# A change to a kernel

A Trainium2 kernel in raw Bass. Each change is traced through the code before it is run; then its result is given, and at the end why.

## The inputs

From the reference program:

~~~python
D_MODEL = 2048
BATCH = 1
SEQ = 256
DEPTH = 2
CHUNK = 64
EXPAND = 2
D_INNER = EXPAND * D_MODEL
HEAD_DIM = 128
N_HEADS = D_INNER // HEAD_DIM
N_LEFT_CHUNKS = 8
BAND = (N_LEFT_CHUNKS + 1) * CHUNK
REL_CLIP = 256
N_REL = 2 * REL_CLIP + 1
Q_BLOCK = 128
N_A_LAYERS = DEPTH // 2
N_B_LAYERS = DEPTH - N_A_LAYERS
EPS = 1e-6
NEG_INF = -1e30
N_META = 16
D_MIX = D_MODEL
CONV_W = D_MIX // 4
CONV_K = 31
HEAD_DIM_2 = 64
N_HEADS_2 = (D_MIX // 2) // HEAD_DIM_2
N_KV = 4
GROUP = N_HEADS_2 // N_KV
ATT_W = N_HEADS_2 * HEAD_DIM_2
KV_W = N_KV * HEAD_DIM_2
WINDOW = 128
BLOCK = 128
ROT_DIM = HEAD_DIM_2 // 4
ROPE_THETA = 500000.0
LRU_W = D_MIX // 4
LRU_HEADS = 8
LRU_HEAD_DIM = LRU_W // LRU_HEADS
LRU_CONV_K = 4
LRU_C = 8.0
IN_WIDTHS = (CONV_W, CONV_W, CONV_W,
             ATT_W, KV_W, KV_W, ATT_W,
             LRU_W, LRU_W)
IN_TOTAL = sum(IN_WIDTHS)
OUT_IN = CONV_W + ATT_W + LRU_W
LN_EPS = 1e-5
DEEPNORM_ALPHA = (2.0 * DEPTH) ** 0.25
NEG_INF_2 = -1e30
def setup_inputs(seed=0):
    out = dict(first_inputs(seed))
    for name, value in second_inputs(seed + 1).items():
        if name != "x":
            out[name + "_2"] = value
    return out
def setup_inputs(seed=0):
    import zlib
    import numpy as np
    out = dict(_drawn_inputs(seed))
    spreads = {}
    factors = {'a_norm': 8.0,
     'a_rel_bias': 8.0,
     'kv_norm': 8.0,
     'f_w': 2.912,
     'b_norm': 8.0,
     'final_norm': 2.888,
     'ln_in_g_2': 2.863,
     'conv_dw_b_2': 8.0,
     'conv_ln_g_2': 52.633,
     'conv_ln_b_2': 52.553,
     'conv_pw_b_2': 38.531,
     'attn_sinks_2': 48.367,
     'lru_conv_b_2': 8.0,
     'lru_ba_2': 200.0,
     'lru_bx_2': 64.0,
     'ln_in_b_2': 4.008}
    for name, (base, spread) in spreads.items():
        noise = np.random.default_rng([zlib.crc32(name.encode()), seed]).standard_normal(out[name].shape)
        drawn = base * np.exp(spread * noise) if base else spread * noise
        out[name] = __import__('jax').numpy.asarray(drawn.astype(out[name].dtype))
    for name, factor in factors.items():
        out[name] = (out[name] * factor).astype(out[name].dtype)
    return out
~~~

## The kernel

This version passes the check below. Parts that the changes do not touch are left out, as marked.

~~~python
from contextlib import ExitStack
import concourse.bass as bass
from concourse import mybir
import numpy as np
F32 = mybir.dt.float32
F32R = mybir.dt.float32r
ALU = mybir.AluOpType
ACT = mybir.ActivationFunctionType
AX_X = mybir.AxisListType.X
P = 128
D = 2048
KT = D // P
S = 256
META = 16
T = S + META
# ... lines 16 to 19 left out
PIECES = 4
PK = KT // PIECES
# ... lines 22 to 33 left out
DEPTH = 2
HD = 64
# ... lines 36 to 39 left out
TAPS = 31
CT = 4
COL = {"val": 0, "glu": 512, "c_gate": 1024, "q": 1536, "k": 2560, "v": 2816, "a_gate": 3072, "r_x": 4096,
       "r_gate": 4608}
U_VAL, U_K, U_V, U_Q, U_RX, U_CGATE, U_AGATE, U_LRU, U_RGATE, U_PW, U_OUT, UNITS_2 = 0, 4, 5, 6, 10, 12, 14, 18, 19, 21, 22, 30
O_LRU, O_RGATE, O_PW, O_OUT, OUTPUTS_2 = 18, 22, 24, 28, 36
TAPS_DURING = (4, 4, 2, 2, 1, 1, 3, 3, 3, 3, 2, 2)
LAYER_VECTORS = ["ln_post_g", "ln_post_b", "conv_dw_b", "conv_ln_g", "conv_ln_b", "conv_pw_b", "lru_conv_b", "lru_ba",
# ... lines 48 to 50 left out
VEC_ROWS = 80
CONV_ROWS = TAPS * CT
# ... lines 53 to 57 left out
def shape_constants():
# ... lines 59 to 61 left out
    parts["ident"] = (q == k).astype(np.float32)
# ... lines 63 to 95 left out
    at, columns = {}, 0
    for name, a in parts.items():
        at[name] = (columns, a.shape[1])
        columns += a.shape[1]
# ... lines 100 to 125 left out
def build_program(nc, io, const_at):
    with ExitStack() as ctx:
# ... lines 128 to 135 left out
        x_res = sb("x_res", [P, KT, T])
        scratch = sb("scratch", [P, 17730])
# ... lines 138 to 141 left out
        ps_s = ctx.enter_context(nc.psum_tensor("ps_s", [P, 2, 512], F32))
        ps_t = ctx.enter_context(nc.psum_tensor("ps_t", [P, 2, 512], F32))
        cum_dram = nc.dram_tensor("cumulative_log_forget", (HEADS, S), F32).ap()
        ident, ones = consts[:, 0:P], consts[:, P:2 * P]
        x1 = x_res[:, :, META:T]
# ... lines 147 to 170 left out
        before = p_t.rearrange("p a b -> p (a b)")
# ... lines 172 to 182 left out
        val, a_gates = slots[:, 0:4, :], slots[:, 0:8, :]
        att = slots[:, 8:16, :]
        k_spread = slots[:, 16:20, :]
        c_gates, r_gates = slots[:, 20:24, :], slots[:, 24:28, :]
        rows_in = scratch[:, 24 * T:24 * T + 2 * P].rearrange("p (a b) -> p a b", a=2)
# ... lines 188 to 211 left out
        vec = two.take(VEC_ROWS)
        taps = two.take(TAPS * CT)
        lru_c8 = two.take(2, CT)
        small = two.take(4, CT)
# ... lines 216 to 227 left out
        in_hi, in_lo, y_hi, y_lo = (operand[:, n * KT * T:(n + 1) * KT * T].rearrange("p (k n) -> p k n", n=T)
# ... lines 229 to 234 left out
        proj_free = sem("proj_free")
# ... lines 236 to 288 left out
        rows_landed = sem("rows_landed")
        rows_turned = sem("rows_turned")
# ... lines 291 to 300 left out
        affine_act = sem("affine_act")
        affine_scaled = sem("affine_scaled")
        affine_pool = sem("affine_pool")
        in_hi_ready = sem("in_hi_ready")
        in_split = sem("in_split")
# ... lines 306 to 332 left out
        gate_tanh = sem("gate_tanh")
        gate_used = sem("gate_used")
        y_ready = sem("y_ready")
        y_hi_ready = sem("y_hi_ready")
        y_split = sem("y_split")
        exp_lam_in = sem("exp_lam_in")
        exp_lam = sem("exp_lam")
# ... lines 340 to 345 left out
        rc_tap = sem("rc_tap")
# ... lines 347 to 362 left out
        def _(sp):
            def load_unit(unit, w, row0, column):
                for s in range(PIECES):
                    sp.wait_ge(pieces_split, unit * PIECES + s + 1)
                    rows = w[row0 + s * PK * P:row0 + (s + 1) * PK * P, :]
                    src = rows.rearrange("(k p) n -> p k n", p=P)[:, :, bass.ds(column, UNIT_N)]
# ... lines 369 to 372 left out
            for dst, name in ((consts[:, 0:P], "ident"), (consts[:, P:2 * P], "ones"), (tri, "tri"),
# ... lines 374 to 425 left out
            def load_rows(unit, w, row0, column, first=0):
                for s in range(PIECES):
                    sp.wait_ge(pieces_split, unit * PIECES + s + 1)
                    rows = w[bass.ds(row0 + (s + first) % PIECES * PK * P, PK * P), :]
                    src = rows.rearrange("(k p) n -> p k n", p=P)[:, :, bass.ds(column, UNIT_N)]
                    sp.dma_start(w_raw[:, s], src).then_inc(raw_landed[s], 16)
            with sp.Fori(0, DEPTH) as l:
                u0 = UNIT_2 + UNITS_2 * l
                sp.wait_ge(affine_act, 4 * l + 4)
                sp.wait_ge(affine_pool, 4 * l + 4)
                sp.dma_start(rows_in[0:VEC_ROWS, 0, :], io["layer_rows"][bass.ds(l, 1)].rearrange("a r p -> (a r) p"))\
                  .then_inc(rows_landed, 16)
                sp.dma_start(rows_in[0:CONV_ROWS, 1, :], io["conv_rows"][bass.ds(l, 1)].rearrange("a r p -> (a r) p"))\
                  .then_inc(rows_landed, 16)
                sp.dma_start(sinks, io["attn_sinks_2"][bass.ds(l, 1), :].to_broadcast([P, HEADS_2]))\
                  .then_inc(rows_landed, 16)
# ... lines 442 to 460 left out
                with sp.Fori(0, OUT_N) as j:
                    load_rows(u0 + U_OUT + j, w_out, l * D, j * UNIT_N, first=1)
# ... lines 463 to 470 left out
        def _(pool):
            pool.wait_ge(consts_in, 16 * (5 + len(VECTORS) + 3))
            for phase in phases:
                if phase == "B":
                    pool.wait_ge(cum_copied, 1)
                with pool.Fori(0, PAIRS) as i:
# ... lines 477 to 487 left out
                    else:
                        for t, cols, keys in ((0, slice(0, P), P), (1, slice(P, 384), S)):
# ... lines 490 to 504 left out
            def affine_half(n, g, b):
                for c in range(4):
                    pool.wait_ge(ln_scaled, 4 * n + c + 1)
                    rows = slice(4 * c + 2, 4 * c + 4)
                    over_rows = [a[:, rows].unsqueeze(2).to_broadcast([P, 2, T]) for a in (g, b)]
                    pool.tensor_tensor(x_res[:, rows, :], x_res[:, rows, :], over_rows[0], ALU.mult).then_inc(affine_scaled, 1)
                    pool.wait_ge(affine_scaled, 4 * n + c + 1)
                    pool.tensor_tensor(x_res[:, rows, :], x_res[:, rows, :], over_rows[1], ALU.add).then_inc(affine_pool, 1)
# ... lines 513 to 517 left out
            with pool.Fori(0, DEPTH) as l:
                def divide_by_sums(i):
                    pool.wait_ge(recip_2_ready, PAIRS_2 * l + i + 1)
                    for rows, dst, part_sums, width in ((P, s2[:, :, 0:144], sums_2[:, 0, :], 144),
                                                        (P, s2[:, :, 146:418], sums_2[:, 1, :], T),
                                                        (META, sm[0:META, :, 0:META], sums_2[0:META, 2, :], META)):
                        m = pool.tensor_tensor(dst, dst, part_sums.unsqueeze(2).to_broadcast([rows, 2, width]), ALU.mult)
                    m.then_inc(p_2_ready, 1)
                with pool.Fori(0, 3) as i:
                    divide_by_sums(i)
                pool.wait_ge(proj_free, OUTPUT_2 + OUTPUTS_2 * l + U_RX + 1 + 3)
                def tap_of(column):
                    return vec[:, column:column + CT].unsqueeze(2).to_broadcast([P, CT, T])
                w = VEC["lru_conv_w"]
                pool.tensor_tensor(rc, r_pad[:, :, 0:T], tap_of(w), ALU.mult).then_inc(rc_tap, 1)
                pool.wait_ge(rc_tap, 8 * l + 1)
                pool.tensor_tensor(rc, rc, tap_of(VEC["lru_conv_b"]), ALU.add).then_inc(rc_tap, 1)
                for j in range(1, 4):
# ... lines 536 to 545 stand in the diff
        def _(act):
            act.sem_inc(s_added, 1)
            act.sem_inc(o_2_taken, 1)
            def split_hi(unit, s):
                piece = unit * PIECES + s
                act.wait_ge(raw_landed[s], 16 * unit + 16)
                act.wait_ge(pieces_used, piece + 1)
                act.activation(w_hi[:, s], w_raw[:, s], ACT.Copy).then_inc(hi_ready, 1)
            def copy_half(last_unit, output, bank):
                act.wait_ge(pieces_used, PIECES * (last_unit + 2))
                act.wait_ge(proj_free, output + 2)
                act.activation(part, proj[:, 2 * bank:2 * bank + 2, S:512], ACT.Copy).then_inc(half_copied, 1)
# ... lines 558 to 560 left out
            def h_his(vector, dst, pairs):
                for pair_of_tiles in pairs:
                    for k in (2 * pair_of_tiles, 2 * pair_of_tiles + 1):
                        m = act.activation(dst[:, k, 0:S], x1[:, k, :], ACT.Identity, scale=gain(vector, k))
                    m.then_inc(h_hi, 1)
            act.wait_ge(consts_in, 16 * (5 + len(VECTORS) + 3))
            act.activation(fw_hi[:], fw, ACT.Copy).then_inc(fw_hi_ready, 1)
# ... lines 568 to 577 left out
            def gated_hi(og0, c):
                act.wait_ge(og_done, og0 + 2 * c + 3)
                act.activation(gated[:, 4 * c:4 * c + 4, 0:S], og[:, 4 * c:4 * c + 4, :], ACT.Copy).then_inc(og_hi, 1)
            def pair(phase, i, last):
# ... lines 582 to 593 left out
                for h in range(2):
                    for t, (a, b) in enumerate(((0, P), (P, 384))):
                        act.activation(scores[:, h, a:b], scores[:, h, a:b], ACT.Exp, bias=row_max[:, t, h:h + 1],
# ... lines 597 to 604 left out
                act.activation(p_t, ps_t[:, :, 0:384], ACT.Copy).then_inc(pt_ready, 1)
# ... lines 606 to 611 left out
            for phase in phases:
# ... lines 613 to 616 left out
                if phase == "B":
                    h_his("b_norm", h_q, range(4, 8))
                    act.wait_ge(gate_exp_in, 1)
                    act.activation(gate_t, gate_u, ACT.Exp, scale=-1.0).then_inc(gate_exp, 1)
# ... lines 621 to 658 left out
                    split_hi(u + 2, s)
                out_update(phase, j, 1, last=True)
            root_of(2)
            def layer_norm(n, g, b):
                act.wait_ge(ln_summed, n + 1)
                act.activation(ln_mu, ps_t[:, 0, 0:T], ACT.Copy, scale=1.0 / D).then_inc(ln_mu_ready, 1)
                for c in range(4):
                    act.wait_ge(centred, 4 * n + c + 1)
                    if c >= 2:
                        act.wait_ge(ln_sq_used, 4 * n + c - 1)
# ... lines 669 to 679 stand in the diff
                act.wait_ge(pieces_used, PIECES * (unit + 2))
                act.wait_ge(proj_free, output + 2)
                act.activation(dst, proj[:, 2 * bank:2 * bank + 2, 0:T], ACT.Copy, scale=scale).then_inc(proj_free, 1)
            def hi_of(dst, src):
                act.activation(dst, src, ACT.Copy).then_inc(y_hi_ready, 1)
# ... lines 685 to 699 stand in the diff
                act.wait_ge(conv_in, l + 1)
                for j in range(4, 10):
                    for s in range(PIECES):
                        split_hi(u0 + j + 1, s)
                    dst = k_raw if j == U_K else v_raw if j == U_V else slots[:, 8 + 2 * (j - U_Q):10 + 2 * (j - U_Q), :]
                    copy_output(u0 + j, o0 + j, j % 2, dst)
                def exponentials(n):
                    act.wait_ge(neg_max_ready, n + 1)
                    for h in range(2):
                        act.activation(s2[:, h, 0:145], s2[:, h, 0:145], ACT.Exp, bias=neg_max[:, 0, h:h + 1],
                                       accum_out=sums_2[:, 0, h:h + 1])
                        act.activation(s2[:, h, 145:418], s2[:, h, 145:418], ACT.Exp, bias=neg_max[:, 1, h:h + 1],
                                       accum_out=sums_2[:, 1, h:h + 1])
                        m = act.activation(sm[0:META, h, :], sm[0:META, h, :], ACT.Exp, bias=neg_max[0:META, 2, h:h + 1],
                                           accum_out=sums_2[0:META, 2, h:h + 1])
                    m.then_inc(exp_2_done, 1)
                def split_part_hi(unit, s, shape):
                    act.wait_ge(raw_landed[s], 16 * unit + 16)
                    act.wait_ge(pieces_used, unit * PIECES + s + 1)
                    act.activation(part_of(w_hi, s, shape), part_of(w_raw, s, shape), ACT.Copy).then_inc(hi_ready, 1)
                def copy_turned(i):
                    act.wait_ge(turned_2, PAIRS_2 * l + i + 1)
                    act.activation(pt2, ps_t[:, :, 0:384], ACT.Copy).then_inc(pt2_ready, 1)
                def copy_head_outputs(i):
                    act.wait_ge(o_2_done, PAIRS_2 * l + i + 1)
                    act.activation(att[:, i, :], ps_t[:, 0, 0:T], ACT.Copy).then_inc(o_2_taken, 1)
                for i in range(PAIRS_2):
                    j = U_RX + i
                    u, o = u0 + j, o0 + j
                    if i == 7:
                        act.wait_ge(c_summed, l + 1)
                        act.wait_ge(rc_tap, 8 * l + 8)
                        act.activation(c_stat[:, 0, :], ps_s[:, 0, 0:T], ACT.Copy, scale=1.0 / CONV_D).then_inc(c_mu_ready, 1)
                    split_next = split_hi if i < 7 else lambda unit, s: split_part_hi(unit, s, "tile")
# ... lines 734 to 740 left out
                    if i == 5:
                        act.wait_ge(rc_tap, 8 * l + 8)
# ... lines 743 to 748 left out
                    if i < 2:
                        copy_output(u, o, i % 2, r_pad[:, 2 * i:2 * i + 2, 3:3 + T])
                    elif i < 4:
                        copy_output(u, o, i % 2, c_gates[:, 2 * i - 4:2 * i - 2, :], 0.5)
                    else:
                        if i == 4:
                            act.wait_ge(rc_tap, 8 * l + 8)
                        copy_output(u, o, i % 2, a_gates[:, 2 * i - 8:2 * i - 6, :], 0.5)
                def gate_tanhs(count, src):
                    if count:
                        act.wait_ge(gate_used, 5 * l + count)
                    act.activation(tanh_2, src, ACT.Tanh).then_inc(gate_tanh, 1)
                for t in range(CT):
                    split_hi(u0 + U_RGATE, t)
                    act.wait_ge(proj_free, o0 + O_LRU + t + 2)
# ... lines 764 to 766 left out
                    act.activation(lru_i[:, t, :], proj[:, 2 * bank + 1, 0:T], ACT.Sigmoid,
                                   bias=vec[:, VEC["lru_bx"] + t:VEC["lru_bx"] + t + 1]).then_inc(proj_free, 1)
                u, o = u0 + U_RGATE, o0 + O_RGATE
# ... lines 770 to 777 left out
                gate_tanhs(0, conv)
                act.wait_ge(lru_c_ready, l + 1)
                act.wait_ge(proj_free, o0 + O_LRU + 3 + 3)
                act.wait_ge(lru_ix, l + 1)
                for t in range(CT):
                    act.activation(lru_a[:, t, :], lru_r[:, t, :], ACT.Exp, scale=lru_c8[:, 1, t:t + 1])
                    m = act.activation(lru_t[:, t, :], lru_r[:, t, :], ACT.Tanh, scale=lru_c8[:, 0, t:t + 1])
                m.then_inc(lru_act, 1)
                split_hi(u + 1, 3)
                copy_output(u, o, 0, r_gates[:, 0:2, :], 0.5)
                split_part_hi(u + 2, 0, "columns")
                act.wait_ge(gate_used, 5 * l + 1)
                hi_of(y_hi[:, 12:16, :], conv)
                gate_tanhs(1, a_gates[:, 0:4, :])
# ... lines 792 to 814 stand in the diff
                hi_of(y_hi[:, 12:16, :], conv)
                with act.Fori(0, OUT_N) as j:
                    for s in range(PIECES):
                        split_hi(u0 + U_OUT + 1 + j, s)
                layer_norm(l + 1, vec[:, 0:KT], vec[:, KT:2 * KT])
            for c in range(4):
                act.wait_ge(rows_turned_out, 2 * c + 2)
                act.activation(out_rows[:, 1, c * 512:(c + 1) * 512], proj[:, (2 * c + 1) % 4, :], ACT.Copy)\
                   .then_inc(copied_out_act, 1)
        @block.tensor
        def _(pe):
            pe.sem_inc(pieces_used, PIECES)
            def multiply(unit, bank, rhs, first=True, last=True, chunk_wait=None):
                for s in range(PIECES):
# ... lines 829 to 831 left out
                    for kk in range(PK):
                        k = s * PK + kk
                        for t in range(2):
                            cols = slice(t * P, (t + 1) * P)
# ... lines 836 to 850 left out
            pe.transpose(ps_s[:, 0, 0:len(VECTORS) * KT], vec_rows[0:len(VECTORS) * KT, :],
                         ident[0:len(VECTORS) * KT, 0:len(VECTORS) * KT]).then_inc(vec_turned, 1)
            pe.wait_ge(x_landed, 16)
            for j in range(KT // 2):
                if j >= 4:
                    pe.wait_ge(x_copied, j - 3)
                for kk in range(2):
                    for t in range(2):
                        k = 2 * j + kk
                        m = pe.transpose(proj[:, j % 4, kk * S + t * P:kk * S + (t + 1) * P],
                                         x_in[:, t, k * P:(k + 1) * P], ident)
                m.then_inc(x_turned, 1)
            def pair(phase, i, last):
# ... lines 864 to 867 left out
                pe.wait_ge(proj_free, output + 2)
                multiply(unit + 1, 1, other)
                pe.wait_ge(proj_free, output + 3)
# ... lines 871 to 880 left out
                for h in range(2):
                    for c in range(3):
                        pe.transpose(ps_t[:, h, c * P:(c + 1) * P], scores[:, h, (0, P, 2 * P)[c]:(0, P, 2 * P)[c] + P], ident)
                    for t in range(2):
                        m = pe.transpose(ps_s[:, h, t * P:(t + 1) * P], v_t[:, h, t * P:(t + 1) * P], ident)
                m.then_inc(turned, 1)
                if not last:
                    pe.wait_ge(proj_free, output + 5)
# ... lines 889 to 918 left out
            for phase in phases:
# ... lines 920 to 925 left out
                pe.wait_ge(proj_free, OUTPUT0[phase] + 1)
# ... lines 927 to 936 left out
                def halves(j, bank, peeled=False):
                    unit = UNIT0[phase] + UNITS_ATT + 2 * j
                    pe.wait_ge(proj_free, OUTPUT0[phase] + UNITS_ATT + j + 1)
# ... lines 940 to 944 left out
                    wait = (lambda s: pe.wait_ge(og_split, 8 * r + 4 + s + 1)) if peeled else None
                    multiply(unit + 1, bank, gated[:, KT:2 * KT], first=False, chunk_wait=wait)
# ... lines 947 to 953 left out
            for k in range(KT):
                m = pe.transpose(ps_s[:, 0, k * META:(k + 1) * META], meta_in[:, k * P:(k + 1) * P], ident[0:META, 0:META])
# ... lines 956 to 971 left out
            def multiply_piece(unit, bank, s, hi, lo, chunk_wait=None):
# ... lines 973 to 975 left out
                for kk in range(PK):
                    k = s * PK + kk
                    for t in range(2):
                        m = products(bank, t, s, kk, slice(t * P, (t + 1) * P), hi[:, k, :], lo[:, k, :], k == 0, k == KT - 1)
                m.then_inc(pieces_used, 1)
            def multiply_2(unit, output, bank, hi, lo, chunk_wait=None, after=()):
                pe.wait_ge(proj_free, output + 1)
                for s in range(PIECES):
                    multiply_piece(unit, bank, s, hi, lo, chunk_wait)
                    for piece, work, *arguments in after:
                        if piece == s:
                            work(*arguments)
# ... lines 988 to 1000 stand in the diff
                def spread_keys(r):
                    pe.wait_ge(proj_free, o0 + U_K + 3)
                    if r == 1:
                        pe.wait_ge(k_spread_ready, KV_HEADS * l + 2)
                    for e, banks in ((0, ps_s), (1, ps_t)):
                        for turned_side in range(2):
                            m = pe.matmul(banks[:, turned_side, 0:T], spread[:, 2 * e + turned_side, :], k_raw[:, r, :],
                                          start=True, stop=True)
                        m.then_inc(kv_turned, 1)
                def turn_values():
                    pe.wait_ge(k_spread_ready, KV_HEADS * l + 4)
                    pe.wait_ge(proj_free, o0 + U_V + 3)
                    for t in range(2):
                        pe.transpose(ps_s[0:META, 0, t * P:(t + 1) * P], v_raw[:, t, 0:META], ident)
                        for r in range(2):
                            m = pe.transpose(ps_t[:, r, t * P:(t + 1) * P], v_raw[:, t, META + r * P:META + (r + 1) * P], ident)
                    m.then_inc(v_turned, 1)
                def exchange_queries(r, banks):
                    pe.wait_ge(proj_free, o0 + U_Q + r + 3)
# ... lines 1020 to 1023 left out
                    for e in range(2):
                        m = pe.matmul(banks[:, e, 0:T], perm, att[:, 2 * r + e, :], start=True, stop=True)
                    m.then_inc(q_turned, 1)
                multiply_2(u0 + U_Q, o0 + U_Q, 0, in_hi, in_lo, after=((1, spread_keys, 0),))
                multiply_2(u0 + U_Q + 1, o0 + U_Q + 1, 1, in_hi, in_lo, after=((1, spread_keys, 1),))
                multiply_2(u0 + U_Q + 2, o0 + U_Q + 2, 0, in_hi, in_lo,
                           after=((0, turn_values), (2, exchange_queries, 0, ps_s)))
                multiply_2(u0 + U_Q + 3, o0 + U_Q + 3, 1, in_hi, in_lo,
                           after=((0, exchange_queries, 1, ps_t), (2, exchange_queries, 2, ps_s)))
                def score(i):
# ... lines 1034 to 1037 left out
                    for h in range(2):
                        rows = slice(HD * h, HD * h + HD)
                        q, k = att[rows, i, :], k_spread[rows, i // 2, :]
# ... lines 1041 to 1044 left out
                def turn_probabilities(i, bank, output_before):
                    pe.wait_ge(p_2_ready, PAIRS_2 * l + i + 1)
                    pe.wait_ge(o_2_taken, PAIRS_2 * l + i + 1)
                    pe.wait_ge(proj_free, output_before + 3)
                    for h in range(2):
                        pe.transpose(ps_t[:, h, 0:P], s2[:, h, META:144], ident)
                        pe.transpose(ps_t[:, h, P:2 * P], s2[:, h, 162:290], ident)
                        pe.transpose(ps_t[:, h, 2 * P:3 * P], s2[:, h, 290:418], ident)
                        out = proj[0:META, 2 * bank + h, :]
                        pe.transpose(out[:, 0:META], sm[0:META, h, 0:META], ident[0:META, 0:META])
                        pe.transpose(out[:, META:144], s2[:, h, 0:META], ident)
                        m = pe.transpose(out[:, 144:T], s2[:, h, 146:162], ident)
                    m.then_inc(turned_2, 1)
                def head_values(i):
                    pe.wait_ge(pt2_ready, PAIRS_2 * l + i + 1)
                    pe.wait_ge(ptm_ready, PAIRS_2 * l + i + 1)
                    values_of = slice(HD * (i // 2), HD * (i // 2) + HD)
# ... lines 1062 to 1073 left out
                for i in range(PAIRS_2):
# ... lines 1075 to 1077 left out
                    else:
                        extra = [(0, turn_probabilities, i - 1, (i + 1) % 2, o0 + j - 1), (0, score, i), (1, head_values, i - 1)]
# ... lines 1080 to 1083 left out
                    multiply_2(u0 + j, o0 + j, i % 2, in_hi, in_lo, after=extra)
                u, o = u0 + U_LRU, o0 + O_LRU
                pe.wait_ge(y_split, 6 * l + 1)
                for s in range(PIECES):
                    pe.wait_ge(pieces_split, u * PIECES + s + 1 + PIECES)
                    pe.wait_ge(proj_free, o + s + 1)
                    for gate_side in range(2):
                        m = products(s % 2, gate_side, s, 0, slice(gate_side * P, (gate_side + 1) * P),
                                     y_hi[:, 8 + s, :], y_lo[:, 8 + s, :], True, True)
                    m.then_inc(pieces_used, 1)
                multiply_2(u0 + U_RGATE, o0 + O_RGATE, 0, in_hi, in_lo,
                           after=((0, turn_probabilities, 7, 1, o0 + O_LRU + 3), (1, head_values, 7)))
                multiply_2(u0 + U_RGATE + 1, o0 + O_RGATE + 1, 1, in_hi, in_lo)
                u, o = u0 + U_PW, o0 + O_PW
                pe.wait_ge(y_split, 6 * l + 2)
                for s in range(PIECES):
                    pe.wait_ge(pieces_split, u * PIECES + s + 1 + PIECES)
                    pe.wait_ge(proj_free, o + s + 1)
                    for kk in range(CT):
                        m = products(s % 2, 0, s, kk, slice(0, P), y_hi[:, 12 + kk, :], y_lo[:, 12 + kk, :],
# ... lines 1104 to 1106 left out
                multiply_2(u0 + U_OUT, o0 + O_OUT, 0, y_hi, y_lo, lambda s: pe.wait_ge(y_split, 6 * l + splits[s]))
                with pe.Fori(0, (OUT_N - 2) // 2) as m3:
                    for jj in range(2):
                        j = 2 * m3 + 1 + jj
                        multiply_2(u0 + U_OUT + j, o0 + O_OUT + j, (1 + jj) % 2, y_hi, y_lo)
                multiply_2(u0 + U_OUT + OUT_N - 1, o0 + O_OUT + OUT_N - 1, 1, y_hi, y_lo)
                layer_norm_sums(l + 1, OUT_N * l + OUT_N + 1)
            for c in range(4):
                pe.wait_ge(affine_act, 4 * DEPTH + c + 1)
                pe.wait_ge(affine_pool, 4 * DEPTH + c + 1)
                for t in range(2):
# ... lines 1118 to 1120 left out
                    for kk in range(4):
                        m = pe.transpose(proj[:, bank, kk * P:(kk + 1) * P],
                                         x_res[:, 4 * c + kk, META + t * P:META + (t + 1) * P], ident)
                    m.then_inc(rows_turned_out, 1)
        @block.vector
        def _(dve):
            step = Steps(dve, dve_step)
            dve.sem_inc(pieces_split, PIECES)
            dve.sem_inc(proj_free, 2)
            dve.sem_inc(og_done, 1)
            dve.sem_inc(bias_ready, 1)
            def split_lo(unit, s):
                dve.wait_ge(hi_ready, unit * PIECES + s + 1)
                dve.tensor_tensor(w_lo[:, s], w_raw[:, s], w_hi[:, s].bitcast(F32), ALU.subtract).then_inc(pieces_split, 1)
            def take_output(output, bank, dst):
                dve.wait_ge(half_copied, output + 1)
                dve.tensor_tensor(dst, proj[:, 2 * bank:2 * bank + 2, 0:S], part, ALU.add).then_inc(proj_free, 1)
            def take_scaled(output, bank, dst, scale=1.0):
                take_output(output, bank, dst)
                dve.wait_ge(proj_free, output + 3)
                dve.scalar_tensor_tensor(dst, dst, scale, rstd.unsqueeze(1).to_broadcast([P, 2, S]), ALU.mult, ALU.mult)\
# ... lines 1142 to 1155 left out
            def h_los(first, vector, dst, pairs):
                for pair_of_tiles in pairs:
                    dve.wait_ge(h_hi, first + pair_of_tiles + 1)
                    for k in (2 * pair_of_tiles, 2 * pair_of_tiles + 1):
                        m = dve.scalar_tensor_tensor(dst[:, k, S:512], x1[:, k, :], gain(vector, k),
                                                     dst[:, k, 0:S].bitcast(F32), ALU.mult, ALU.subtract)
# ... lines 1162 to 1168 left out
            dve.tensor_tensor(fw_lo[:], fw, fw_hi[:].bitcast(F32), ALU.subtract).then_inc(fw_split, 1)
            for s in range(PIECES):
                split_lo(0, s)
# ... lines 1172 to 1188 left out
            def gated_lo(r, c):
                dve.wait_ge(og_hi, 8 * r + c + 1)
                chunk = slice(4 * c, 4 * c + 4)
                dve.tensor_tensor(gated[:, chunk, S:512], og[:, chunk, :], gated[:, chunk, 0:S].bitcast(F32), ALU.subtract)\
                   .then_inc(og_split, 1)
            def pair(phase, i, last):
# ... lines 1195 to 1197 left out
                for s in range(PIECES):
                    split_lo(unit + 2, s)
                take_scaled(output + 1, 1, k_t)
                for s in range(PIECES):
                    split_lo(unit + 3, s)
# ... lines 1203 to 1206 left out
                split_lo(unit + 4, 0)
# ... lines 1208 to 1212 left out
                split_lo(unit + 4, 1)
# ... lines 1214 to 1220 left out
                split_lo(unit + 4, 2)
                split_lo(unit + 4, 3)
# ... lines 1223 to 1225 left out
                take_scaled(output + 3, 1, g_t, scale=0.5)
                dve.wait_ge(turned, n + 1)
                dve.tensor_copy(v_tok, ps_s[:, :, 0:S]).then_inc(v_tok_ready, 1)
                if not last:
                    split_lo(unit + 5, 0)
                dve.wait_ge(tanh_done, n + 1)
                dve.scalar_tensor_tensor(tanh_g, tanh_g, 1.0, g_t, ALU.add, ALU.mult).then_inc(silu_ready, 1)
                if not last:
                    for s in range(1, PIECES):
                        split_lo(unit + 5, s)
                    take_scaled(output + 4, 0, q_t, scale=SCALE)
# ... lines 1237 to 1263 left out
            for phase in phases:
# ... lines 1265 to 1277 left out
                for s in range(PIECES):
                    split_lo(UNIT0[phase] + 1, s)
                if phase == "B":
                    copy_sums()
                take_scaled(OUTPUT0[phase], 0, q_t, scale=SCALE)
# ... lines 1283 to 1287 left out
                for c in range(8):
                    if 1 <= c < 7:
                        gated_lo(r, c + 1)
                    split_lo(unit + 1 + c // 4, c % 4)
                def out_update(j, bank, last=False):
                    output = OUTPUT0[phase] + UNITS_ATT + j
                    take_output(output, bank, v_t)
                    dve.wait_ge(proj_free, output + 3)
# ... lines 1296 to 1302 left out
                with dve.Fori(0, (OUT_N - 2) // 2) as m:
                    for jj in range(2):
                        j = 2 * m + 1 + jj
                        u = unit + 2 * j
                        for half in range(2):
                            for s in range(PIECES):
                                split_lo(u + 1 + half, s)
# ... lines 1310 to 1312 left out
                for s in range(PIECES):
                    split_lo(u + 1, s)
                for s in range(PIECES):
                    if phase == "A":
                        h_los(KT // 2, "kv_norm", h_kv, (2 * s, 2 * s + 1) if s < 3 else (6,))
                    split_lo(u + 2, s)
# ... lines 1319 to 1328 left out
            dve.tensor_copy(x_res[:, :, 0:META], ps_s[:, 0, 0:KT * META].rearrange("p (k m) -> p k m", m=META))\
# ... lines 1330 to 1332 left out
            dve.memset(ln_sums[:, 1, :], 0.0)
            dve.tensor_reduce(ln_sums[:, 0, :], x_res.rearrange("p k t -> p t k"), AX_X, ALU.add).then_inc(ln_summable, 1)
            def over(row, n):
                return row.unsqueeze(1).to_broadcast([P, n, T])
            def layer_norm(n):
                dve.wait_ge(ln_mu_ready, n + 1)
                for c in range(4):
                    chunk = x_res[:, 4 * c:4 * c + 4, :]
                    dve.tensor_tensor(chunk, chunk, over(ln_mu, 4), ALU.subtract).then_inc(centred, 1)
                dve.wait_ge(ln_sq_used, 4 * n + 4)
                dve.tensor_scalar(ln_mean, ps_t[:, 1, 0:T], 1.0 / D, LN_EPS, ALU.mult, ALU.add).then_inc(ln_mean_ready, 1)
# ... lines 1344 to 1352 stand in the diff
            def split_part_lo(unit, s, shape):
                dve.wait_ge(hi_ready, unit * PIECES + s + 1)
                dve.tensor_tensor(part_of(w_lo, s, shape), part_of(w_raw, s, shape), part_of(w_hi, s, shape).bitcast(F32),
                                  ALU.subtract).then_inc(pieces_split, 1)
            def lo_of(count, chunk, src):
                dve.wait_ge(y_hi_ready, 6 * l + count)
                rows = slice(4 * chunk, 4 * chunk + 4)
                return dve.tensor_tensor(y_lo[:, rows, :], src, y_hi[:, rows, :].bitcast(F32), ALU.subtract)\
                          .then_inc(y_split, 1)
            def silu_of(count, dst, half):
                dve.wait_ge(gate_tanh, 5 * l + count)
                dve.scalar_tensor_tensor(dst, tanh_2, 1.0, half, ALU.add, ALU.mult).then_inc(gate_used, 1)
                dve.wait_ge(gate_used, 5 * l + count)
            with dve.Fori(0, DEPTH) as l:
# ... lines 1367 to 1377 stand in the diff
                dve.wait_ge(rows_copied, l + 1)
                lam = vec[:, VEC["lru_lambda"]:VEC["lru_lambda"] + CT]
                dve.scalar_tensor_tensor(small[:, 0, :], lam, -1.0, lam, ALU.mult, ALU.max).then_inc(exp_lam_in, 1)
                dve.tensor_scalar(small[:, 2, :], lam, -1.0, 0.0, ALU.mult, ALU.max)
                dve.tensor_scalar(half_ln, vec[:, VEC["conv_ln_g"]:VEC["conv_ln_b"] + CT].rearrange("p (a b) -> p a b", a=2),
                                  0.5, None, ALU.mult)
                dve.wait_ge(exp_lam, l + 1)
                step(dve.tensor_scalar(small[:, 0, :], small[:, 1, :], 2.0, None, ALU.add))
                step(dve.reciprocal(small[:, 0, :], small[:, 0, :]))
                step(dve.tensor_tensor(small[:, 1, :], small[:, 1, :], small[:, 0, :], ALU.mult))
                step(dve.tensor_tensor(small[:, 0, :], small[:, 1, :], small[:, 1, :], ALU.mult))
                step(dve.tensor_scalar(small[:, 3, :], small[:, 0, :], 1.0 / 19, None, ALU.mult))
                for c in range(8, 0, -1):
                    step(dve.scalar_tensor_tensor(small[:, 3, :], small[:, 3, :], 1.0 / (2 * c + 1), small[:, 0, :],
                                                  ALU.add, ALU.mult))
                step(dve.scalar_tensor_tensor(small[:, 3, :], small[:, 3, :], 1.0, small[:, 1, :], ALU.add, ALU.mult))
# ... lines 1394 to 1400 stand in the diff
                dve.wait_ge(pads_ready, 1)
                dve.scalar_tensor_tensor(c_pad[:, :, TAPS - 1:TAPS - 1 + T], tanh_2, 1.0, val, ALU.add, ALU.mult).then_inc(conv_in, 1)
                dve.wait_ge(conv_in, l + 1)
                for t in range(CT):
                    b = VEC["conv_dw_b"] + t
                    m = dve.tensor_scalar(conv[:, t, :], c_pad[:, t, 0:T], taps[:, t:t + 1], vec[:, b:b + 1], ALU.mult, ALU.add)
                m.then_inc(conv_tap, 1)
                taps_done = [1]
                def add_taps(count):
                    for tap in range(taps_done[0], taps_done[0] + count):
# ... lines 1411 to 1431 left out
                def rotate_queries(r, banks):
# ... lines 1433 to 1437 left out
                    q = att[:, 2 * r:2 * r + 2, :]
# ... lines 1439 to 1444 left out
                for j in range(U_K, U_RX):
                    for s in range(PIECES):
                        split_lo(u0 + j + 1, s)
# ... lines 1448 to 1471 left out
                for i in range(PAIRS_2):
                    j = U_RX + i
                    split_next = split_lo if i < 7 else lambda unit, s: split_part_lo(unit, s, "tile")
# ... lines 1475 to 1481 left out
                    if i == 7:
                        dve.wait_ge(c_mu_ready, l + 1)
                        dve.tensor_tensor(conv, conv, over(c_stat[:, 0, :], CT), ALU.subtract).then_inc(c_centred, 1)
# ... lines 1485 to 1487 left out
                    if i == 5:
                        lo_of(1, 2, rc)
# ... lines 1490 to 1494 left out
                for s in range(PIECES):
                    split_lo(u0 + U_RGATE, s)
# ... lines 1497 to 1500 left out
                split_lo(u + 1, 0)
# ... lines 1502 to 1505 left out
                split_lo(u + 1, 1)
# ... lines 1507 to 1510 left out
                m.then_inc(c_affine, 1)
                split_lo(u + 1, 2)
                dve.wait_ge(c_affine, l + 1)
                silu_of(1, conv, conv)
                split_lo(u + 1, 3)
                split_part_lo(u + 2, 0, "columns")
                lo_of(2, 3, conv)
                dve.wait_ge(lru_act, l + 1)
                step(dve.tensor_tensor(lru_r, lru_a, lru_a, ALU.mult))
                dve.scalar_tensor_tensor(lru_r, lru_r, 1.0, lru_t, ALU.add, ALU.mult).then_inc(lru_v_ready, 1)
# ... lines 1521 to 1546 stand in the diff
                    output = o0 + O_OUT + j
                    dve.wait_ge(pieces_used, PIECES * (unit + 2))
                    dve.wait_ge(proj_free, output + 2)
                    xs = x_res[:, bass.ds(2 * j, 2), :]
                    dve.scalar_tensor_tensor(xs, xs, ALPHA, proj[:, 2 * bank:2 * bank + 2, 0:T], ALU.mult, ALU.add)\
                       .then_inc(proj_free, 1)
                    dve.wait_ge(proj_free, output + 3)
                    dve.wait_ge(ln_summable, OUT_N * l + j + 1)
                    dve.tensor_tensor(ln_sums, ln_sums, xs, ALU.add).then_inc(ln_summable, 1)
                with dve.Fori(0, OUT_N // 2) as m3:
                    for jj in range(2):
                        j = 2 * m3 + jj
                        for s in range(PIECES):
                            split_lo(u0 + U_OUT + 1 + j, s)
# ... lines 1561 to 1569 left out
def layout(inputs):
    arrays = {name: np.ascontiguousarray(inputs[name]) for name in NAMES}
    rows = [inputs[name + "_2"].reshape(DEPTH, -1, P) for name in LAYER_VECTORS]
    arrays["layer_rows"] = np.ascontiguousarray(np.concatenate(rows, 1))
    arrays["conv_rows"] = np.ascontiguousarray(inputs["conv_dw_w_2"].reshape(DEPTH, -1, P))
    blocks = np.zeros((DEPTH, P, CT, 2 * P), inputs["lru_wa_2"].dtype)
    for g, name in enumerate(("lru_wa_2", "lru_wx_2")):
        w = inputs[name]
        for e in range(2):
            rows, cols = slice(64 * e, 64 * e + 64), slice(P * g + 64 * e, P * g + 64 * e + 64)
            blocks[:, rows, :, cols] = w[:, e::2].transpose(0, 2, 1, 3)
# ... lines 1581 to 1595 left out
~~~

## The check

Each version is built for the chip and then run in the instruction-level simulator with its race detector on. The run must end, and the outputs must be finite and agree with the reference within bounds. A version can fail by a data race, a semaphore race, a deadlock, NaN or inf, wrong values, a read of memory that it has not written, or a refusal by the build. The simulator fills memory that was never written with NaN and refuses most reads of bytes that still belong to an earlier tile.

## Change 1, to the kernel above

~~~diff
--- before.py
+++ after.py
@@ -536,10 +536,12 @@
                     pool.tensor_tensor(tapped, r_pad[:, :, j:j + T], tap_of(w + 4 * j), ALU.mult).then_inc(rc_tap, 1)
                     pool.wait_ge(rc_tap, 8 * l + 2 * j + 1)
                     pool.tensor_tensor(rc, rc, tapped, ALU.add).then_inc(rc_tap, 1)
-                    pool.wait_ge(rc_tap, 8 * l + 2 * j + 2)
+                    if j < 3:
+                        pool.wait_ge(rc_tap, 8 * l + 2 * j + 2)
                 with pool.Fori(3, PAIRS_2) as i:
                     divide_by_sums(i)
                 pool.wait_ge(proj_free, OUTPUT_2 + OUTPUTS_2 * l + O_LRU + 3 + 3)
+                pool.wait_ge(rc_tap, 8 * l + 8)
                 pool.tensor_tensor(lru_i, lru_i, rc, ALU.mult).then_inc(lru_ix, 1)
                 affine_half(l + 1, vec[:, 0:KT], vec[:, KT:2 * KT])
         @block.scalar
@@ -669,11 +671,18 @@
                     act.activation(ln_sq[c % 2], x_res[:, 4 * c:4 * c + 4, :], ACT.Square).then_inc(ln_squared, 1)
                 act.wait_ge(ln_mean_ready, n + 1)
                 act.activation(ln_root, ln_mean, ACT.Sqrt).then_inc(ln_root_ready, 1)
-                for c in range(4):
+                def affine(c):
                     act.wait_ge(ln_scaled, 4 * n + c + 1)
                     for k in (4 * c, 4 * c + 1):
                         m = act.activation(x_res[:, k, :], x_res[:, k, :], ACT.Identity, scale=g[:, k:k + 1], bias=b[:, k:k + 1])
                     m.then_inc(affine_act, 1)
+                affine(0)
+                for c in range(4):
+                    if c < 3:
+                        affine(c + 1)
+                    act.wait_ge(affine_act, 4 * n + c + 1)
+                    act.wait_ge(affine_pool, 4 * n + c + 1)
+                    act.activation(in_hi[:, 4 * c:4 * c + 4, :], x_res[:, 4 * c:4 * c + 4, :], ACT.Copy).then_inc(in_hi_ready, 1)
             g, b = (gains[:, VECTORS.index(v) * KT:(VECTORS.index(v) + 1) * KT] for v in ("ln_in_g_2", "ln_in_b_2"))
             layer_norm(0, g, b)
             def copy_output(unit, output, bank, dst, scale=1.0):
@@ -685,15 +694,12 @@
             with act.Fori(0, DEPTH) as l:
                 u0 = UNIT_2 + UNITS_2 * l
                 o0 = OUTPUT_2 + OUTPUTS_2 * l
-                for c in range(4):
-                    act.wait_ge(affine_act, 4 * l + c + 1)
-                    act.wait_ge(affine_pool, 4 * l + c + 1)
-                    act.activation(in_hi[:, 4 * c:4 * c + 4, :], x_res[:, 4 * c:4 * c + 4, :], ACT.Copy).then_inc(in_hi_ready, 1)
-                act.wait_ge(exp_lam_in, l + 1)
-                act.activation(small[:, 1, :], small[:, 0, :], ACT.Exp, scale=-1.0).then_inc(exp_lam, 1)
                 for j in range(4):
                     for s in range(PIECES):
                         split_hi(u0 + j + 1, s)
+                    if j == 0:
+                        act.wait_ge(exp_lam_in, l + 1)
+                        act.activation(small[:, 1, :], small[:, 0, :], ACT.Exp, scale=-1.0).then_inc(exp_lam, 1)
                     copy_output(u0 + j, o0 + j, j % 2, slots[:, 2 * j:2 * j + 2, :], 0.5)
                 act.wait_ge(proj_free, o0 + 4 + 2)
                 act.activation(tanh_2, slots[:, 4:8, :], ACT.Tanh).then_inc(glu_tanh, 1)
@@ -792,23 +798,23 @@
                 split_part_hi(u + 2, 1, "columns")
                 act.wait_ge(lru_v_ready, l + 1)
                 act.activation(lru_r, lru_r, ACT.Sqrt).then_inc(lru_root, 1)
+                split_part_hi(u + 2, 2, "columns")
                 act.wait_ge(y_ready, 4 * l + 1)
                 hi_of(y_hi[:, 0:4, :], att[:, 0:4, :])
+                split_part_hi(u + 2, 3, "columns")
                 gate_tanhs(2, a_gates[:, 4:8, :])
-                split_part_hi(u + 2, 2, "columns")
-                split_part_hi(u + 2, 3, "columns")
+                copy_output(u + 1, o + 1, 1, r_gates[:, 2:4, :], 0.5)
                 act.wait_ge(y_ready, 4 * l + 2)
                 hi_of(y_hi[:, 4:8, :], att[:, 4:8, :])
-                gate_tanhs(3, c_gates)
-                copy_output(u + 1, o + 1, 1, r_gates[:, 2:4, :], 0.5)
                 act.wait_ge(proj_free, o + 1 + 3)
-                gate_tanhs(4, r_gates)
+                gate_tanhs(3, r_gates)
                 u, o = u0 + U_PW, o0 + O_PW
                 for s in range(PIECES):
                     split_hi(u + 1, s)
                     act.wait_ge(proj_free, o + s + 2)
                     act.activation(conv[:, s, :], proj[:, 2 * (s % 2), 0:T], ACT.Identity,
                                    bias=vec[:, VEC["conv_pw_b"] + s:VEC["conv_pw_b"] + s + 1]).then_inc(proj_free, 1)
+                gate_tanhs(4, c_gates)
                 act.wait_ge(y_ready, 4 * l + 3)
                 hi_of(y_hi[:, 8:12, :], lru_t)
                 act.wait_ge(y_ready, 4 * l + 4)
@@ -988,13 +994,14 @@
             with pe.Fori(0, DEPTH) as l:
                 u0 = UNIT_2 + UNITS_2 * l
                 o0 = OUTPUT_2 + OUTPUTS_2 * l
-                pe.wait_ge(rows_landed, 48 * l + 48)
-                pe.transpose(ps_s[:, 0, 0:VEC_ROWS], rows_in[0:VEC_ROWS, 0, :], ident[0:VEC_ROWS, 0:VEC_ROWS])
-                pe.transpose(ps_s[:, 1, 0:CONV_ROWS], rows_in[0:CONV_ROWS, 1, :], ident[0:CONV_ROWS, 0:CONV_ROWS])\
-                  .then_inc(rows_turned, 1)
+                def turn_rows():
+                    pe.wait_ge(rows_landed, 48 * l + 48)
+                    pe.transpose(ps_s[:, 0, 0:VEC_ROWS], rows_in[0:VEC_ROWS, 0, :], ident[0:VEC_ROWS, 0:VEC_ROWS])
+                    pe.transpose(ps_s[:, 1, 0:CONV_ROWS], rows_in[0:CONV_ROWS, 1, :], ident[0:CONV_ROWS, 0:CONV_ROWS])\
+                      .then_inc(rows_turned, 1)
                 for j in range(U_K):
                     wait = (lambda s: pe.wait_ge(in_split, 4 * l + s + 1)) if j == 0 else None
-                    multiply_2(u0 + j, o0 + j, j % 2, in_hi, in_lo, wait)
+                    multiply_2(u0 + j, o0 + j, j % 2, in_hi, in_lo, wait, after=((2, turn_rows),) if j == 0 else ())
                 multiply_2(u0 + U_K, o0 + U_K, 0, in_hi, in_lo)
                 multiply_2(u0 + U_V, o0 + U_V, 1, in_hi, in_lo)
                 pe.wait_ge(consts_2_in, 16 * 5)
@@ -1344,9 +1351,18 @@
                 dve.wait_ge(ln_root_ready, n + 1)
                 step(dve.reciprocal(ln_rstd, ln_root))
                 step(refine(ln_rstd, ln_mean, ln_spare))
-                for c in range(4):
+                def scale(c):
                     chunk = x_res[:, 4 * c:4 * c + 4, :]
                     dve.tensor_tensor(chunk, chunk, over(ln_rstd, 4), ALU.mult).then_inc(ln_scaled, 1)
+                scale(0)
+                scale(1)
+                for c in range(4):
+                    if c < 2:
+                        scale(c + 2)
+                    rows = slice(4 * c, 4 * c + 4)
+                    dve.wait_ge(in_hi_ready, 4 * n + c + 1)
+                    dve.tensor_tensor(in_lo[:, rows, :], x_res[:, rows, :], in_hi[:, rows, :].bitcast(F32), ALU.subtract)\
+                       .then_inc(in_split, 1)
             layer_norm(0)
             steps_before = step.base + step.done
             LAYER_STEPS = 52
@@ -1367,11 +1383,8 @@
                 u0 = UNIT_2 + UNITS_2 * l
                 o0 = OUTPUT_2 + OUTPUTS_2 * l
                 step.start(steps_before + LAYER_STEPS * l)
-                for c in range(4):
-                    rows = slice(4 * c, 4 * c + 4)
-                    dve.wait_ge(in_hi_ready, 4 * l + c + 1)
-                    dve.tensor_tensor(in_lo[:, rows, :], x_res[:, rows, :], in_hi[:, rows, :].bitcast(F32), ALU.subtract)\
-                       .then_inc(in_split, 1)
+                for s in range(3):
+                    split_lo(u0 + 1, s)
                 dve.wait_ge(rows_turned, l + 1)
                 dve.tensor_copy(vec, ps_s[:, 0, 0:VEC_ROWS])
                 dve.tensor_copy(taps, ps_s[:, 1, 0:CONV_ROWS]).then_inc(rows_copied, 1)
@@ -1394,7 +1407,8 @@
                 step(dve.scalar_tensor_tensor(small[:, 3, :], small[:, 3, :], 2.0, small[:, 2, :], ALU.mult, ALU.add))
                 dve.tensor_scalar(lru_c8[:, 0, :], small[:, 3, :], LRU_C, None, ALU.mult)
                 dve.tensor_scalar(lru_c8[:, 1, :], small[:, 3, :], -LRU_C, None, ALU.mult).then_inc(lru_c_ready, 1)
-                for j in range(4):
+                split_lo(u0 + 1, 3)
+                for j in range(1, 4):
                     for s in range(PIECES):
                         split_lo(u0 + j + 1, s)
                 dve.wait_ge(glu_tanh, l + 1)
@@ -1521,26 +1535,28 @@
                 split_part_lo(u + 2, 1, "columns")
                 silu_of(2, a_gates[:, 0:4, :], a_gates[:, 0:4, :])
                 dve.tensor_tensor(att[:, 0:4, :], att[:, 0:4, :], a_gates[:, 0:4, :], ALU.mult).then_inc(y_ready, 1)
+                split_part_lo(u + 2, 2, "columns")
+                split_part_lo(u + 2, 3, "columns")
+                silu_of(3, a_gates[:, 4:8, :], a_gates[:, 4:8, :])
+                dve.tensor_tensor(att[:, 4:8, :], att[:, 4:8, :], a_gates[:, 4:8, :], ALU.mult).then_inc(y_ready, 1)
+                lo_of(3, 0, att[:, 0:4, :])
+                split_lo(u0 + U_OUT, 0)
+                lo_of(4, 1, att[:, 4:8, :])
+                split_lo(u0 + U_OUT, 1)
                 dve.wait_ge(lru_root, l + 1)
                 step(dve.tensor_tensor(lru_r, lru_r, lru_i, ALU.mult))
                 for t in range(CT):
                     m = dve.tensor_tensor_scan(lru_t[:, t, :], lru_a[:, t, :], lru_r[:, t, :], 0.0, ALU.mult, ALU.add)
                 step(m)
-                silu_of(3, a_gates[:, 4:8, :], a_gates[:, 4:8, :])
-                dve.tensor_tensor(att[:, 4:8, :], att[:, 4:8, :], a_gates[:, 4:8, :], ALU.mult).then_inc(y_ready, 1)
-                split_part_lo(u + 2, 2, "columns")
-                lo_of(3, 0, att[:, 0:4, :])
-                split_part_lo(u + 2, 3, "columns")
-                lo_of(4, 1, att[:, 4:8, :])
-                silu_of(4, c_gates, c_gates)
-                silu_of(5, r_gates, r_gates)
+                silu_of(4, r_gates, r_gates)
                 dve.tensor_tensor(lru_t, lru_t, r_gates, ALU.mult).then_inc(y_ready, 1)
-                for s in range(PIECES):
-                    split_lo(u0 + U_OUT, s)
+                split_lo(u0 + U_OUT, 2)
+                silu_of(5, c_gates, c_gates)
                 dve.wait_ge(proj_free, o0 + O_PW + 3 + 3)
                 dve.tensor_tensor(conv, conv, c_gates, ALU.mult).then_inc(y_ready, 1)
                 step(dve.memset(ln_sums, 0.0))
                 lo_of(5, 2, lru_t)
+                split_lo(u0 + U_OUT, 3)
                 lo_of(6, 3, conv)
                 def mixed(j, bank):
                     unit = u0 + U_OUT + j
~~~

### Trace

1. Hunks in order.
 - Pool: the last `rc_tap` wait moves to just before `lru_i * rc`.
 - ACT `layer_norm`: `affine(c)` runs one chunk ahead, and the `in_hi` copies (`in_hi_ready`) move inside, so they also run for n=2.
 - ACT layer start: the `in_hi` loop goes, and the Exp on `small` moves behind `split_hi(u0+1, 0..3)`.
 - ACT tail: the order of splits, gate tanhs and the `r_gates` copy changes.
 - PE: `turn_rows` (ps_s, `rows_turned`) runs after piece 2 of unit u0.
 - DVE `layer_norm`: `scale` is interleaved with the `in_lo` writes (`in_split`).
 - DVE layer start: `split_lo(u0+1, 0..2)` comes before `rows_turned`, and piece 3 comes after the lambda chain.
 - DVE tail: silu, `lo_of` and U_OUT splits are reordered.

2. Pool. `rc_tap` gets 2 + 3*2 = 8 increments per layer. With j=3 the skipped wait was 8l+8. The divisions between touch s2, sm and sums_2. `pool.wait_ge(rc_tap, 8 * l + 8)` stands before the read of `rc`, and before the next layer's first increment. ACT's own readers wait for 8l+8. The read-after-write is covered.

3. Could `layer_norm` lock up between ACT, Pool and DVE? With n=0, DVE issues scale 0, 1 and 2, then waits `in_hi_ready` >= 1. ACT does affine(0) at ln_scaled 1 and affine(1) at 2, waits affine_act 1 and affine_pool 1, and writes in_hi chunk 0. DVE writes in_lo 0, issues scale(3), and waits for 2. ACT does affine(2), needing ln_scaled 3, which is present. At c=2, affine(3) needs 4, issued before DVE's wait for 2. At c=3 there is no further affine. Pool needs only ln_scaled. No cycle.

4. Are the bytes right? ACT reads x_res chunk c after both affine semaphores reach 4n+c+1. Each is incremented by one engine, in chunk order. DVE reads x_res and in_hi after `in_hi_ready`, which follows both affines. Scale of a later chunk touches other rows. Layer l consumes values from n=l: PE waits `in_split, 4 * l + s + 1`, and n=l produces 4l+1..4l+4. Counts agree.

5. Write-after-read on in_hi and in_lo for n=l+1. The last PE readers are RGATE+1. ACT's `split_part_hi(u+2, 3)` waits for its piece 3, and DVE's matching lo follows. Both precede the norm. For n=0 the chain goes through `ln_summed`, issued after the earlier phases' products.

6. n=2 is new: in_hi and in_lo are written though nothing multiplies them. Could `out_rows` overlap them? The first of PE's final transposes wait only for affine_act and affine_pool, so ACT's first `out_rows[:, 1]` writes are not ordered after DVE's last in_lo work. The placement of `out_rows` is in left-out lines. Likewise, ACT may now write in_hi 0 while DVE still reads `ln_rstd` for scale 2, where earlier all four affines preceded it. The place of `ln_rstd` is also unseen. Neither overlap is shown, so this remains residual risk.

7. `turn_rows` and the weight splits. DVE's `split_lo(u0+1, s)` for s=0..2 needs hi_ready, hence ACT's split_hi, hence pieces_used (u0+1)*4+s+1. The initial 4 plus unit u0's pieces 0..2 meet that. PE then runs turn_rows, needing only `rows_landed`, and goes on to piece 3, which was split earlier. ACT's split_hi of piece 3 follows, then it waits `exp_lam_in`, which DVE sends after rows_turned. DVE waits exp_lam, finishes the chain, and does split_lo(u0+1, 3). No circle.

8. ps_s and rows_in. The rows sit at 24*T, the place of `r_gates`, if slots start at scratch column 0. r_gates is written at RGATE outputs, far later, after PE products that follow turn_rows. The next PE write to ps_s is spread_keys(0), in unit U_Q. PE cannot pass piece 3 of unit u0+1 before DVE's split_lo(u0+1, 3), which follows the DVE copies out of ps_s. The DVE write of `vec` comes after in_hi_ready 4l+4, so both affines have finished reading the old vectors.

9. Tail, tanh_2 pairing. The ACT order is conv, a 0:4, a 4:8, r, c with counts 0..4. DVE's silu_of 1..5 is conv, a 0:4, a 4:8, r, c. Each tanh waits for the gate_used of the one before. They match.

10. y_ready: DVE increments for att 0:4, att 4:8, lru_t, conv. ACT consumes 1, 2, 3, 4 in that order. The y_hi_ready counts 3..6 go to chunks 0, 1, 2, 3, and lo_of 3..6 take the same chunks. y_split order is unchanged, so the left-out `splits` keep their meaning.

11. Tail deadlock walk. After y_ready 1, DVE needs hi of part 2 and part 3. ACT does part 2 after lru_v_ready (already sent), hi_of 0:4 on y_ready 1, then part 3 and tanh(2) on gate_used 2. DVE's silu_of(3) passes and gives gate_used 3 and y_ready 2. ACT copies r_gates 2:4, needing RGATE+1 products, whose pieces were split earlier. It then does hi_of 4:8 and tanh(3).
 DVE next waits for hi of U_OUT piece 0. ACT's PW loop supplies it after PE's PW piece 0, which needs y_split 6l+2, PW splits and proj_free, all earlier. The loop over s=0..3 has ACT free each output and waits on no later DVE work. PE's s=2 needs output o freed, which ACT did at s=0. DVE's piece 1 passes.

12. Then DVE takes lru_root, the scan, and silu_of(4) on tanh(3), giving y_ready 3. split_lo piece 2 passes. ACT finishes PW and issues tanh(4) on gate_used 4; silu_of(5) passes. After proj_free O_PW+6, conv is multiplied and y_ready 4 sent. lo_of(5) needs y_hi_ready 5, which y_ready 3 allows. Piece 3 and lo_of(6) follow. PE's OUT piece 3 then runs.

13. Hazards in the tail. ACT overwrites `conv` only after PW products, which follow lo_of(2)'s read of it. `r_gates` is read by the tanh after `proj_free, o + 1 + 3`. The scan result is stepped before the multiply. The w_lo writes of U_OUT follow hi_ready, itself after PE's use of the PW piece. The number of `step` calls per layer is unchanged, so LAYER_STEPS = 52 still fits. No new operand kind appears; Copy, Identity and tensor_tensor keep their shapes.

14. Weighing: every printed wait has its increment, and each moved access has an ordering chain. The riskiest new access is the early in_lo/in_hi work inside `layer_norm`, closed by `act.wait_ge(affine_pool, 4 * n + c + 1)` and `dve.wait_ge(in_hi_ready, 4 * n + c + 1)`. What is left is an unseen overlap at n=2 with `out_rows`, which would be a data race. The forecast is a pass.

Verdict before the run: it passes the check (chance of passing: 80 in 100).

### Result

The version passed the check.

## Why change 1 passed

A near version failed with a data race:

~~~text
RaceCondition: Single-core race (core 0)
READ(scratch) without proper synchronization with prior op WRITE(scratch) which is Activation instruction #1287, but this READ is only synchronized with Activation instructions through #1286.
Prior Instruction I-3422 : ACT Activation wait:S[proj_free]>=R[Activation_tmp_3419] out=[dt.float32@scratch_set+7072:[[17730, 128], [1, 544]]] in=[dt.float32@proj_set+1024:[[2048, 128], [512, 2], [1, 272]], 0, 0.5, 0] func=ActivationFunctionType.Copy  update:S[proj_free]++1
[cut]
~~~

From that version to this one:

~~~diff
--- before.py
+++ after.py
@@ -807,4 +807,5 @@
                 act.wait_ge(y_ready, 4 * l + 2)
                 hi_of(y_hi[:, 4:8, :], att[:, 4:8, :])
+                act.wait_ge(proj_free, o + 1 + 3)
                 gate_tanhs(3, r_gates)
                 u, o = u0 + U_PW, o0 + O_PW
~~~

The easiest place to break is the reordered Activation tail. There `copy_output(u + 1, o + 1, 1, r_gates[:, 2:4, :], 0.5)` writes half of `r_gates`, and `gate_tanhs(3, r_gates)` on the same engine reads all of it, with only one `hi_of` between them.

`proj_free` starts at 2, so freeing output o+1 raises it to o+4. That is exactly what `act.wait_ge(proj_free, o + 1 + 3)` asks for. The wait inside `copy_output`, `output + 2`, is o+3 and proves only the output before.

The near version differs by that one line. Its message names the pair's writer: an Activation Copy with scale 0.5, input at `proj` 1024 (bank 1) and output at `scratch` 7072. 7072 = 26 * 272, slots 26 and 27, hence `r_gates[:, 2:4, :]`. The reader is likely the tanh. It was covered only through #1286, while the copy is #1287. The other waits, `y_ready` 4l+2 and `gate_used` 5l+3, come from Vector work that does not use this copy.

The deciding rule, that issue order on one engine does not cover a read after a write, follows from the message together with the one-line diff; the printed part of the message does not name the reader. The Trainium skill's VectorE page reports the same for back-to-back Vector instructions, and for a ScalarE accumulator output used as the next scale. This plain ScalarE case is not run on a chip.

The trace in hindsight. The forecast was right. Step 13 decided it: "`r_gates` is read by the tanh after `proj_free, o + 1 + 3`" is the protection whose removal raced, though step 14 ranked the `in_lo`/`in_hi` work as riskier. Step 6 rested on left-out placements of `out_rows` and `ln_rstd`; the pass shows that the simulator's detector found no race there. Step 8's condition, slots starting at `scratch` column 0, is supported by the near message, since 7072 = 26 * 272. Step 10 relied on the unseen `splits` list, and the pass is consistent with it.

To carry over. When a copy is moved close to a read of its result on the same engine, check that a semaphore wait or an explicit drain between them covers this very copy, here by reaching the count that it produces, output + 3, and not only the count the copy itself waited for.
